# A change to a kernel

A Trainium2 kernel in raw Bass. Each change is traced through the code before it is run; then its result is given, and at the end why.

## The inputs

From the reference program:

~~~python
D_MODEL = 1024
BATCH = 1
SEQ = 512
DEPTH = 1
N_META = 16
CONV_WIDTH = 3
D_CONV = D_MODEL
CONV_GROUPS = 16
SB_HEAD_DIM = 64
SB_HEADS = 16
D_ATTN = SB_HEADS * SB_HEAD_DIM
N_BRANCH = 2
D_IN = 3 * D_CONV + 3 * D_ATTN + N_BRANCH * D_MODEL
D_FF = 2816
Q_BLOCK = 128
RMS_EPS = 1e-6
CHUNK = 64
SSM_WIDTH = 1024
SSM_GROUP = 16
SSM_GROUPS = SSM_WIDTH // SSM_GROUP
SSM_STATE = 64
DT_MIN = 1e-3
DT_MAX = 1e-1
MLA_HEADS = 16
QK_NOPE = 64
QK_ROPE = 32
V_HEAD = 64
Q_LORA = 256
KV_LORA = 256
MLA_WIDTH = MLA_HEADS * V_HEAD
ROPE_BASE = 10000.0
EPS = 1e-6
IN_SPLITS = (SSM_WIDTH, SSM_WIDTH, Q_LORA, KV_LORA, QK_ROPE, MLA_WIDTH, D_MODEL, D_MODEL)
IN_WIDTH = sum(IN_SPLITS)
_drawn_inputs = setup_inputs
def setup_inputs(seed=0):
    out = dict(first_inputs(seed))
    for name, value in second_inputs(seed + 1).items():
        if name != "x":
            out[name + "_2"] = value
    return out
def setup_inputs(seed=0):
    import zlib
    import numpy as np
    out = dict(_drawn_inputs(seed))
    spreads = {}
    factors = {'b_gate': 8.0,
     'b_ada_2': 6.686,
     'g_pre_2': 8.0,
     'ssm_log_dt_2': 34.12,
     'ssm_a_re_2': 64.0,
     'ssm_a_im_2': 24.296,
     'ssm_b_re_2': 36.664,
     'ssm_b_im_2': 37.4,
     'ssm_c_re_2': 35.4,
     'ssm_c_im_2': 37.784,
     'b_glu_2': 62.835,
     'g_q_norm_2': 8.0,
     'g_kv_norm_2': 8.0,
     'g_post_2': 50.31}
    for name, (base, spread) in spreads.items():
        noise = np.random.default_rng([zlib.crc32(name.encode()), seed]).standard_normal(out[name].shape)
        drawn = base * np.exp(spread * noise) if base else spread * noise
        out[name] = __import__('jax').numpy.asarray(drawn.astype(out[name].dtype))
    for name, factor in factors.items():
        out[name] = (out[name] * factor).astype(out[name].dtype)
    return out
~~~

## The kernel

This version passes the check below. Parts that the changes do not touch are left out, as marked.

~~~python
from contextlib import ExitStack
import concourse.bass as bass
from concourse import mybir
import numpy as np
F32 = mybir.dt.float32
F32R = mybir.dt.float32r
I32 = mybir.dt.int32
ALU = mybir.AluOpType
ACT = mybir.ActivationFunctionType
AX = mybir.AxisListType
P = 128
D = 1024
# ... lines 13 to 15 left out
L1 = META + SEQ
HALF = L1 // 2
# ... lines 18 to 59 left out
SCORE = 1440
DIAGONAL = [(0, P), (512 + 80, P), (1024, P), (1296, P), (1008, META)]
KPAD = 5 * P
# ... lines 63 to 65 left out
SUB = 8
# ... lines 67 to 102 left out
def as_lin(x):
    return x if isinstance(x, Lin) else Lin(x)
def val(x):
    return as_lin(x).value
# ... lines 107 to 129 left out
def halves(ap):
    return ap.rearrange("p (h t) -> p h t", h=2)
def build(nc, weights, cond, params, tokens, bmat, cmat, positions, out):
    ctx = ExitStack()
    with ctx:
        def sem(name):
            return ctx.enter_context(nc.semaphore(name))
        BASE = 16512
        def sb(name, shape, offset, dt=F32):
            return nc.alloc_sbuf_tensor_at(name, shape, dt, offset=BASE + offset)
        UNIT = DT * L1 * 4
        WH = sb("WH", [P, SPLIT, JOB], 0, F32R)
        WL = sb("WL", [P, SPLIT, JOB], 16384, F32R)
        WR = sb("WR", [P, RAW, JOB], 32768)
        U = [40960 + UNIT * k for k in range(9)]
        def act_tile(name, unit, dt=F32R):
            return sb(name, [P, DT * L1], U[unit], dt)
        XH, XL = act_tile("XH", 0), act_tile("XL", 1)
        YH, YL = act_tile("YH", 2), act_tile("YL", 3)
        OH, OL = act_tile("OH", 4), act_tile("OL", 5)
        MH, ML = act_tile("MH", 6), act_tile("ML", 7)
        H = act_tile("H", 2, F32)
        F = act_tile("F", 3, F32)
        FH = sb("FH", [P, FT * SEQ], U[3], F32R)
        FL = sb("FL", [P, FT * SEQ], U[3] + FT * SEQ * 4, F32R)
        F2 = sb("F2", [P, DT * SEQ], U[0])
        X0 = act_tile("X0", 2, F32)
        A0 = U[6]
        LH = sb("LH", [P, SCORE], A0, F32R)
        LL = sb("LL", [P, SCORE], A0 + 4 * SCORE, F32R)
# ... lines 160 to 173 stand in the diff
        VT = sb("VT", [P, L1], M1 + 2112)
        CV = sb("CV", [P, L1], M1 + 4224)
# ... lines 176 to 181 stand in the diff
        STAGE = sb("STAGE", [P, 2, P], M2 + 1024)
        NTRI = sb("NTRI", [P, P], M2 + 2048, F32R)
        NONE = sb("NONE", [P, P], M2 + 2560, F32R)
        CR = sb("CR", [P, 16], M2 + 3072)
        CHL = sb("CHL", [P, DT, 2], M2 + 3136, F32R)
        MST = sb("MST", [48, P], M2 + 1024)
        NP = params.shape[1]
        PRM = sb("PRM", [P, NP], M2 + 3360)
        M3 = -(-(M2 + 3360 + NP * 4) // 32) * 32
        MB = sb("MB", [P, 24], M3)
        GG = sb("GG", [P, 16], M3 + 96)
        MROW = sb("MROW", [P, 4 * P], M3 + 160)
        assert M3 + 160 + 2048 <= 212800
        V = [40960 + 16384 * k for k in range(9)]
        assert V[8] == 172032
        def tile2(name, unit, dt=F32R):
            return sb(name, [P, DT * S2], V[unit], dt)
        X2H, X2L = tile2("X2H", 0), tile2("X2L", 1)
        US = sb("US", [P, GROUPS, NC], V[2])
        SZS = tile2("SZS", 3, F32)
        YG = tile2("YG", 4, F32)
        OMH, OML = tile2("OMH", 0), tile2("OML", 1)
        OM = tile2("OM", 6, F32)
        SGM = tile2("SGM", 7, F32)
# ... lines 206 to 215 left out
        SA1 = sb("SA1", [P, L1], M1 + 4224)
# ... lines 217 to 237 left out
        place, at6 = places(V[6], M1)
# ... lines 239 to 247 left out
        PWI = place("PWI", [P, PAIRS, SUB + 1])
        RVR = place("RVR", [P, PAIRS, SUB])
        RVI = place("RVI", [P, PAIRS, SUB])
# ... lines 251 to 288 left out
        RO = place("RO", [P, S2])
# ... lines 290 to 305 left out
        J = [nc.alloc_psum_tensor(f"J{s}", [P, 1024], F32) for s in range(2)]
        Z = nc.alloc_psum_tensor("Z", [P, 1536], F32)
        ZT = nc.alloc_psum_tensor("ZT", [P, 512], F32)
        PTB = [Z[:, 1024:1536], ZT[:]]
        YP = Z[:, 1024:1536]
        JV = [halves(j[:])[:, :, 0:HALF] for j in J]
        JK = [halves(j[:])[:, :, 0:HALFK] for j in J]
        def sums(half):
            return halves(Z[:, 0:1024])[:, :, 0:half]
        g_pre, g_mix, g_pref, g_ffn, b_gate, cw_mix, cw_ffn = (PARAM[k] for k in (
            "g_pre_mix", "g_post_mix", "g_pre_ffn", "g_post_ffn", "b_gate", "conv_w_mix", "conv_w_ffn"))
        (a_bada, a_gpre2, a_gpost2, a_glat, a_bglu, a_are, a_aim, a_ldt, a_d, a_inv, a_sgn) = (PARAM[k] for k in (
            "b_ada", "g_pre_2", "g_post_2", "g_lat", "b_glu", "a_re", "a_im", "log_dt", "ssm_d", "inv_freq", "sign"))
        in_landed = sem("in_landed")
        x_landed = sem("x_landed")
        h_landed = sem("h_landed")
        w_landed = [sem(f"w_landed{s}") for s in range(RAW)]
        w_hi = sem("w_hi")
        w_lo = sem("w_lo")
        job_done = sem("job_done")
        read_out = [sem(f"read_out{s}") for s in range(2)]
        consts = sem("consts")
        const_r = sem("const_r")
        zeroed = sem("zeroed")
        zeroed_act = sem("zeroed_act")
        c_lo = sem("c_lo")
        sq_done = sem("sq_done")
        sq_summed = sem("sq_summed")
        r_step = sem("r_step")
        r_ready = sem("r_ready")
        xf_ready = sem("xf_ready")
        xh_ready = sem("xh_ready")
        xl_ready = sem("xl_ready")
        t_ready = sem("t_ready")
        h_ready = sem("h_ready")
        qk_hi = sem("qk_hi")
        z_done = sem("z_done")
        soft_step = sem("soft_step")
        sp_ready = sem("sp_ready")
        lf_masked = sem("lf_masked")
        lf_hi = sem("lf_hi")
        lf_lo = sem("lf_lo")
        cum_done = sem("cum_done")
        a_exp = sem("a_exp")
        a_masked = sem("a_masked")
        a_hi = sem("a_hi")
        a_lo = sem("a_lo")
        pv_done = sem("pv_done")
        o_hi = sem("o_hi")
        vt_done = sem("vt_done")
        v_hi = sem("v_hi")
        conv_step = sem("conv_step")
        y_hi = sem("y_hi")
        y_lo = sem("y_lo")
        gate_step = sem("gate_step")
        mf_ready = sem("mf_ready")
        m_hi = sem("m_hi")
        m_lo = sem("m_lo")
        u_copied = sem("u_copied")
        fconv_step = sem("fconv_step")
        gelu_done = sem("gelu_done")
        f_hi = sem("f_hi")
        f_lo = sem("f_lo")
# ... lines 369 to 446 left out
        def _(sp):
# ... lines 448 to 507 left out
            def load_us(half):
                for k in range(2):
                    sp.wait_ge(u_stored[k], val(16 * (2 * half + 2)))
                g = slice(half * GROUPS // 2, (half + 1) * GROUPS // 2)
# ... lines 512 to 588 left out
        def _(pe):
            def job(n, t, xh, xl, ready=None, before=0, start=0, half=HALF):
# ... lines 591 to 595 left out
                for k in range(8):
                    w = slice(k * P, (k + 1) * P)
# ... lines 598 to 605 left out
            def real(n, t):
# ... lines 607 to 609 left out
                for k in range(8):
                    w = slice(k * P, (k + 1) * P)
# ... lines 612 to 631 left out
                pe.wait_ge(mod_landed, 16)
                pe.transpose(ZT[:, 0:48], MST[:], IDENT[0:48, 0:48]).then_inc(mod_turned, 1)
            def sum_squares(q, first, last, half=HALF):
                q = as_lin(q)
                pe.wait_ge(sq_done, val(q + 1))
                for h in range(2):
                    mm = pe.matmul(Z[:, 512 * h:512 * h + half], ONES[:],
                                   SQ[:, q % 2, h * half:(h + 1) * half], start=first, stop=last,
                                   skip_group_check=True)
                mm.then_inc(sq_summed, 1)
            def last_squares(q, half=HALF):
                for first, src, ready, count in ((True, SA1, sq_summed, q), (False, SQ[:, q % 2], sq_done, q + 1)):
                    pe.wait_ge(ready, val(count))
                    for h in range(2):
                        mm = pe.matmul(Z[:, 512 * h:512 * h + half], ONES[:], src[:, h * half:(h + 1) * half],
                                       start=first, stop=not first, skip_group_check=True)
                mm.then_inc(sq_summed, 1)
            pe.wait_ge(consts, 3)
            for m in range(DT):
                sum_squares(Q_PRE + m, m == 0, m == DT - 1)
            def scores(h):
                h = as_lin(h)
                r = slice(64 * (h % 2), 64 * (h % 2) + 64)
                if positive(h):
# ... lines 656 to 665 stand in the diff
                pe.wait_ge(lf_lo, val(h + 1))
                for kt, t0, w, c in PIECES:
                    for jt, u0, v, d in PIECES:
                        a, b = max(t0, u0, P * jt), min(t0 + w, u0 + v)
                        if jt < kt or a >= b:
                            continue
                        for ls in (LH, LL):
                            mm = pe.matmul(Z[:, c + a - t0:c + b - t0], (NTRI if jt == kt else NONE)[:],
                                           ls[:, d + a - u0:d + b - u0], start=False, stop=True,
                                           skip_group_check=True)
                mm.then_inc(cum_done, 1)
            def values(h, t):
                h, t = as_lin(h), as_lin(t)
                pe.wait_ge(read_out[slot(t)], nth(t))
                pe.wait_ge(a_lo, val(h + 1))
                o = J[t % 2]
                parts = [(kt, max(t0, P * kt, x), min(t0 + w, x + HALF), c - t0)
                         for x in (0, HALF) for kt, t0, w, c in PIECES
                         if max(t0, P * kt, x) < min(t0 + w, x + HALF)]
                seen = set()
                for kt, a, b, c in parts:
                    half = a // HALF
                    at = 512 * half - HALF * half
                    for vs, ps in ((VH, AH), (VH, AL), (VL, AH)):
                        mm = pe.matmul(o[:, at + a:at + b], vs[:, kt * P:(kt + 1) * P], ps[:, c + a:c + b],
                                       start=half not in seen, stop=True, skip_group_check=True)
                        seen.add(half)
                mm.then_inc(pv_done, 1)
            def turn_values(t):
                t = as_lin(t)
                pe.wait_ge(read_out[slot(t)], nth(t))
                for kt in range(5):
                    w = min(P, L1 - kt * P)
                    mm = pe.transpose(J[t % 2][0:w, P * kt:P * (kt + 1)], VT[:, kt * P:kt * P + w], IDENT[:])
# ... lines 700 to 706 stand in the diff
                job(n, t + 4, XH, XL)
                pe.wait_ge(read_out[slot(t + 1)], nth(t + 1) + 1)
                pe.wait_ge(read_out[slot(t + 2)], nth(t + 2) + 1)
                scores(h)
                if m.base or m.reg is not None:
                    values(h - 1, t + 5)
                job(n + 1, t + 6, XH, XL)
                turn_values(t + 7)
                ada(n + 2, 2 * P, True, False, m)
                ada(n + 3, 2 * P, False, True, m)
                job(n + 4, t + 8, XH, XL)
                accumulate(h)
                job(n + 5, t + 9, XH, XL)
                scores(h + 1)
                pe.wait_ge(read_out[slot(t + 7)], nth(t + 7) + 1)
                values(h, t + 10)
                if last:
                    job(n + 6, t + 11, XH, XL, start=LIVE, half=HALFK)
                    job(n + 7, t + 12, XH, XL, start=LIVE, half=HALFK)
                else:
                    job(n + 6, t + 11, XH, XL)
                    job(n + 7, t + 12, XH, XL)
                accumulate(h + 1)
            job(N_MIX, T_MIX + 1, XH, XL, xl_ready)
# ... lines 731 to 758 left out
            for m in range(DT):
                t = T_DOWN + m
                pe.wait_ge(read_out[slot(t)], nth(t))
                for k in range(FT):
                    b = FT * m + k
                    n, w = N_DOWN + b // 8, slice(b % 8 * P, (b % 8 + 1) * P)
# ... lines 765 to 780 left out
            def sum_squares2(q, first, last):
                q = as_lin(q)
                pe.wait_ge(sq_done, val(q + 1))
                pe.matmul(Z[:, 0:S2], ONES[:], SQ[:, q % 2, 0:S2], start=first, stop=last,
                          skip_group_check=True).then_inc(sq_summed, 1)
            def job2(n, t, xh, xl, ready=None, before=0):
# ... lines 787 to 790 left out
                for k in range(8):
                    w = slice(k * P, (k + 1) * P)
# ... lines 793 to 803 left out
            def half_rows(x):
                return slice(64 * x, 64 * x + 64)
            def states_in(m):
# ... lines 807 to 818 left out
                for g in range(GT):
                    pr, r = g // 2, half_rows(g % 2)
                    for x, (bb, cp) in enumerate(((BBR, CPR[m % 2]), (BBI, CPI[m % 2]))):
                        at = 512 * (g % 2) + P * (g // 2)
                        mm = pe.matmul(J[(t + 1) % 2][0:GP, at:at + P], bb[r, PT_ * m + pr],
                                       cp[r, pr, 0:SUB].rearrange("p i q -> p (i q)"),
                                       start=x == 0, stop=False, skip_group_check=True)
                    mm = pe.matmul(J[(t + 1) % 2][0:GP, at:at + GP], IDENT[r, r.start:r.start + GP], DD[r, GT * m + g],
                                   start=False, stop=True, skip_group_check=True)
# ... lines 828 to 830 left out
                for g in range(GT):
                    pr, r = g // 2, half_rows(g % 2)
                    for x in range(2):
                        at = 512 * (m % 2) + PT_ * NC * x + NC * pr
                        mm = pe.matmul(Z[r, at:at + NC], BT[:, x, P * pr + 64 * (g % 2):P * pr + 64 * (g % 2) + 64],
                                       US[:, GT * m + g], start=True, stop=True, skip_group_check=True)
                mm.then_inc(b_done, 1)
            def turn_y(m):
# ... lines 839 to 841 left out
                for i in range(SUB):
                    for x in range(2):
                        r = half_rows(x)
                        mm = pe.matmul(ZT[r, NC * i:NC * (i + 1)], YT[r, i].rearrange("p a q -> p (a q)"), IDENT[r, r],
                                       start=True, stop=True, skip_group_check=True)
                mm.then_inc(yt_turned, 1)
            for m in range(DT):
# ... lines 849 to 858 left out
                for a in range(PT_):
                    for g in (a, a + PT_):
                        pe.matmul(YP[half_rows(g // PT_), P * a:P * (a + 1)], US[:, GT * m + g], TK[m % 2][:, g],
                                  start=a == 0, stop=False, skip_group_check=True)
                pe.wait_ge(s_ready, val(m + 1))
                for odd in range(2):
                    for x, (cp, st) in enumerate(((CPR[m % 2], SR[m % 2]), (CPI[m % 2], SI[m % 2]))):
                        for g in (odd, PT_ + 1 - odd, odd + 2, PT_ + 3 - odd):
                            pr, r, at = g // 2, half_rows(g % 2), P * (g % PT_)
                            mm = pe.matmul(YP[half_rows(g // PT_), at:at + P], st[r, pr, 0:NC],
                                           cp[r, pr, 1:SUB + 1].rearrange("p i q -> p (i q)"),
                                           start=False, stop=x == 1, skip_group_check=True)
# ... lines 871 to 885 left out
            def attend(m):
                n, t, h = N_ATT + 4 * m, T_ATT + 8 * m, 2 * m
                s = n % SPLIT
                def gate(j, first, last):
# ... lines 890 to 894 left out
                    for k in range(first, last):
                        w = slice(k * P, (k + 1) * P)
# ... lines 897 to 901 left out
                def up(j, turn, xh, xl):
                    pe.wait_ge(read_out[slot(turn)], nth(turn))
                    for k in range(LATT):
                        w = slice((LATT * j + k) * P, (LATT * j + k + 1) * P)
# ... lines 906 to 918 left out
                def score(u):
# ... lines 920 to 922 left out
                    for a, (qs, ks) in enumerate(((Q2H, K2H), (Q2H, K2L), (Q2L, K2H))):
                        mm = pe.matmul(Z[:, 512 * (u % 2):512 * (u % 2) + P * (i + 1)], qs[x][:, P * i:P * (i + 1)],
                                       ks[x][:, 0:P * (i + 1)], start=a == 0, stop=a == 2, skip_group_check=True)
# ... lines 926 to 934 left out
                def values2(x):
# ... lines 936 to 938 left out
                    for j in range(4):
                        for a, (vs, ps) in enumerate(((V2H, PTH), (V2H, PTL), (V2L, PTH))):
                            mm = pe.matmul(J[(t + 6 + x) % 2][:, P * j:S2], vs[:, P * j:P * (j + 1)],
                                           ps[:, j, P * j:], start=(j == 0 and a == 0), stop=(j == 3 and a == 2),
                                           skip_group_check=True)
# ... lines 944 to 957 left out
                def z_m(first, last):
                    for k in range(first, last):
                        w = slice(k * P, (k + 1) * P)
# ... lines 961 to 992 left out
            repeat(pe, DT, 2, merge)
            for m in range(DT):
                job2(N_OUT2 + m, T_OUT2 + m, M2H, M2L, m2_lo if m == 0 else None)
            pe.wait_ge(sq_summed, Q_POST2 + DT - 1)
            pe.matmul(Z[:, 0:S2], ONES[:], SA2[:], start=True, stop=False, skip_group_check=True)
            sum_squares2(Q_POST2 + DT - 1, False, True)
        @block.scalar
        def _(act):
            def split_hi(n):
                n = as_lin(n)
                if n.base >= N_LAST:
                    return
                act.wait_ge(w_landed[n % RAW], val(16 * (n // RAW) + 16))
                if positive(n - SPLIT + 1):
                    act.wait_ge(job_done, val(n - SPLIT + 1))
                act.activation(WH[:, n % SPLIT, :], WR[:, n % RAW, :], ACT.Copy).then_inc(w_hi, 1)
            def square(q, src, half=HALF):
                q = as_lin(q)
                if positive(q - 1):
                    act.wait_ge(sq_summed, val(q - 1))
                act.activation(halves(SQ[:, q % 2, 0:2 * half]), src, ACT.Square).then_inc(sq_done, 1)
            def job_result(t, n):
                act.wait_ge(job_done, val(as_lin(n) + 1))
                return JV[as_lin(t) % 2]
# ... lines 1017 to 1023 stand in the diff
            for m in range(DT):
                if m % 2 == 0:
                    act.wait_ge(x_landed, 16 * (DT // 2))
                square(Q_PRE + m, halves(X0[:, m * L1:(m + 1) * L1]))
            for n in range(SPLIT - 2):
                split_hi(n)
            def root(e, width=L1):
                r = RB[:, e % 2, 0:width]
# ... lines 1032 to 1037 stand in the diff
            split_hi(SPLIT - 2)
            split_hi(SPLIT - 1)
            def q_hi(m, t, n):
                m = as_lin(m)
# ... lines 1042 to 1051 stand in the diff
            def softplus(h):
                h = as_lin(h)
                act.wait_ge(z_done, val(h + 1))
                if positive(h):
                    act.wait_ge(a_lo, val(h))
                act.activation(E[:], Z[:, 0:SCORE], ACT.Abs).then_inc(soft_step, 1)
                act.wait_ge(soft_step, val(3 * h + 1))
                act.activation(E[:], E[:], ACT.Exp, scale=-1.0).then_inc(soft_step, 1)
                act.wait_ge(soft_step, val(3 * h + 2))
                act.activation(E[:], E[:], ACT.Ln, bias=1.0).then_inc(soft_step, 1)
            def fail_hi(h):
                h = as_lin(h)
                act.wait_ge(lf_masked, val(len(DIAGONAL) * (h + 1)))
                if positive(h):
                    act.wait_ge(cum_done, val(h))
                act.activation(LH[:], E[:], ACT.Copy).then_inc(lf_hi, 1)
            def weight_exp(h):
                h = as_lin(h)
                act.wait_ge(cum_done, val(h + 1))
                act.wait_ge(lf_lo, val(h + 1))
                act.activation(E[:], Z[:, 0:SCORE], ACT.Exp).then_inc(a_exp, 1)
            def weight_hi(h):
                h = as_lin(h)
                act.wait_ge(a_masked, val(len(DIAGONAL) * (h + 1)))
# ... lines 1076 to 1078 left out
            def head_out(h, m, t):
                h = as_lin(h)
                r = slice(64 * (h % 2), 64 * (h % 2) + 64)
                act.wait_ge(pv_done, val(h + 1))
                act.activation(halves(OH[r, cols(m * L1, L1)]), JV[as_lin(t) % 2][r], ACT.Copy).then_inc(o_hi, 1)
            def mix(m, last=False):
# ... lines 1085 to 1094 left out
                act.activation(halves(VT[:]), src, ACT.Copy).then_inc(read_out[(t + 4) % 2], 1)
# ... lines 1096 to 1103 left out
                act.activation(halves(CT[:]), src, ACT.Copy).then_inc(read_out[(t + 6) % 2], 1)
# ... lines 1105 to 1127 left out
            def gates(m):
                n = N_GATE + 4 * m
                first = m.base == 0 and m.reg is None
                for j, g in enumerate((CT, CV)):
# ... lines 1132 to 1139 left out
                    act.activation(halves(g[:, 0:KEPT]), JK[as_lin(t) % 2], ACT.Sigmoid,
# ... lines 1141 to 1155 left out
            for m in range(DT):
# ... lines 1157 to 1160 left out
                act.activation(halves(F[:, m * L1 + LIVE:(m + 1) * L1]), JK[t % 2], ACT.Copy)
                square(Q_MIX + m, JK[t % 2], HALFK)
            def pre_norm_hi(q, e, count):
                for m in range(DT):
                    act.wait_ge(h_ready, val(count * DT + m + 1))
                    square(q + m, halves(H[:, m * L1 + LIVE:(m + 1) * L1]), HALFK)
# ... lines 1167 to 1173 left out
            def up(i):
# ... lines 1175 to 1179 left out
                act.activation(halves(PP[:, 0:KEPT]), JK[as_lin(t) % 2], ACT.Copy).then_inc(read_out[t % 2], 1)
# ... lines 1181 to 1189 left out
            for m in range(DT):
# ... lines 1191 to 1199 left out
                square(Q_FFN + m, halves(J[t % 2][:, 0:SEQ]), HALFS)
# ... lines 1201 to 1216 left out
            for m in range(DT):
# ... lines 1218 to 1229 left out
                if m == 2:
                    act.wait_ge(trig_in, 3)
                    act.activation(SM[6][:], SM[2][:], ACT.Sin).then_inc(trig_out, 1)
                    act.activation(SM[7][:], SM[2][:], ACT.Sin, scale=0.5).then_inc(trig_out, 1)
# ... lines 1234 to 1266 left out
            for k in range(4):
# ... lines 1268 to 1273 left out
                if k == 2:
                    act.wait_ge(trig_in, 4)
                    act.activation(TAB[:], TAB[:], ACT.Sin, scale=PRM[:, a_sgn:a_sgn + 1]).then_inc(trig_out, 1)
            act.wait_ge(pattern, 6)
            for x in range(2):
                act.activation(Q2H[x][96:P], PAT[96:P, 0], ACT.Copy)
                act.activation(Q2L[x][96:P], PAT[96:P, 0], ACT.Copy, scale=0.0)
                act.activation(K2H[x][96:P], PAT[96:P, 1], ACT.Copy, scale=MASKED)
                act.activation(K2L[x][96:P], PAT[96:P, 0], ACT.Copy, scale=0.0).then_inc(kr_hi, 1)
# ... lines 1283 to 1294 left out
            def attend(m):
# ... lines 1296 to 1311 left out
                def exponent(u):
# ... lines 1313 to 1316 left out
                    act.activation(PB[:, u % 2, 0:P * (i + 1)], Z[:, 512 * (u % 2):512 * (u % 2) + P * (i + 1)],
                                   ACT.Exp, scale=SCALE2, bias=NM[:, u:u + 1], accum_out=SU[:, u:u + 1])\
# ... lines 1319 to 1355 left out
            for m in range(DT):
                s = slice(m * S2, (m + 1) * S2)
# ... lines 1358 to 1397 left out
        def _(dve):
            def split_lo(n):
# ... lines 1400 to 1403 left out
                dve.tensor_tensor(WL[:, n % SPLIT, :], WR[:, n % RAW, :], WH[:, n % SPLIT, :].bitcast(F32),
                                  ALU.subtract).then_inc(w_lo, 1)
            def low(dst, src, hi):
                return dve.tensor_tensor(dst, src, hi.bitcast(F32), ALU.subtract)
# ... lines 1408 to 1412 left out
            low(CHL[:, :, 1], CR[:].rearrange("p (k x) -> p k x", x=2)[:, :, 1], CHL[:, :, 1]).then_inc(c_lo, 1)
            def root(e, last, half=HALF):
                dve.wait_ge(sq_summed, val(last))
                r = RB[:, e % 2, 0:2 * half]
                dve.tensor_scalar(halves(r), sums(half), 1.0 / D, EPS, ALU.mult, ALU.add).then_inc(r_step, 1)
                dve.wait_ge(r_step, val(2 * e + 1))
                dve.reciprocal(r, r).then_inc(r_step, 1)
                dve.wait_ge(r_ready, val(e + 1))
                return r
            def normed(src, g, e, r, count, start=0):
                def normed_lo(k):
                    s = slice(k * L1 + start, (k + 1) * L1)
                    dve.wait_ge(xh_ready, val(count * DT + k + 1))
                    low(XL[:, s], [CT, VT][k % 2][:, 0:L1 - start], XH[:, s]).then_inc(xl_ready, 1)
                for m in range(DT):
                    if m >= 2:
                        dve.wait_ge(xl_ready, val(count * DT + m - 1))
                    dve.scalar_tensor_tensor(out=[CT, VT][m % 2][:, 0:L1 - start], in0=src[:, m * L1 + start:(m + 1) * L1],
                                             scalar=PRM[:, g + m:g + m + 1],
                                             in1=r, op0=ALU.mult, op1=ALU.mult).then_inc(xf_ready, 1)
                    if m:
                        normed_lo(m - 1)
                normed_lo(DT - 1)
            for n in range(SPLIT - 2):
                split_lo(n)
            r = root(0, Q_PRE + DT)
            normed(X0, g_pre, 0, r, 0)
            split_lo(SPLIT - 2)
# ... lines 1441 to 1452 stand in the diff
            def softplus(h):
                h = as_lin(h)
                dve.wait_ge(soft_step, val(3 * h + 3))
                dve.scalar_tensor_tensor(out=E[:], in0=Z[:, 0:SCORE], scalar=0.0, in1=E[:],
                                         op0=ALU.max, op1=ALU.add).then_inc(sp_ready, 1)
            def fail_lo(h):
                h = as_lin(h)
                dve.wait_ge(lf_hi, val(h + 1))
                low(LL[:], E[:], LH[:]).then_inc(lf_lo, 1)
            def weight_lo(h):
                h = as_lin(h)
                dve.wait_ge(a_hi, val(h + 1))
                low(AL[:], E[:], AH[:]).then_inc(a_lo, 1)
            def head_out(h, m, t):
                h, t = as_lin(h), as_lin(t)
                r = slice(64 * (h % 2), 64 * (h % 2) + 64)
                dve.wait_ge(o_hi, val(h + 1))
                low(halves(OL[r, cols(m * L1, L1)]), JV[t % 2][r], halves(OH[r, cols(m * L1, L1)]))\
                    .then_inc(read_out[t % 2], 1)
            def mix(m, last=False):
                n, t, h = N_MIX + 2 + 8 * m, T_MIX + 10 * m, 2 * m
                later = m.base or m.reg is not None
                dve.nop().then_inc(read_out[(t + 3) % 2], 1)
                split_lo(n + 3)
# ... lines 1477 to 1487 left out
                low(VL[:, 0:4 * P], J[(t + 7) % 2][:, 0:4 * P], VH[:, 0:4 * P])
                low(VL[0:META, 4 * P:], J[(t + 7) % 2][0:META, 4 * P:5 * P], VH[0:META, 4 * P:])\
# ... lines 1490 to 1498 left out
                dve.tensor_tensor(halves(PP[:, 2:]), JV[(t + 8) % 2], halves(CT[:]), ALU.mult)\
# ... lines 1500 to 1507 left out
                dve.tensor_tensor(halves(CT[:]), JV[(t + 9) % 2], halves(CV[:]), ALU.mult)\
# ... lines 1509 to 1512 left out
                low(YL[:, cols(m * L1, L1)], CT[:], YH[:, cols(m * L1, L1)]).then_inc(y_lo, 1)
# ... lines 1514 to 1519 left out
            def taps(m, w, tiles, step, width=L1, first=2):
                cv = CV[:, 0:width]
                for k in range(3):
                    tap = PRM[:, cols(w + (2 - k) * tiles + m, 1)]
                    src = PP[:, first - k:first - k + width]
                    if k == 0:
                        dve.tensor_scalar(cv, src, tap, None, ALU.mult).then_inc(step, 1)
                    else:
                        dve.scalar_tensor_tensor(out=cv, in0=src, scalar=tap, in1=cv,
                                                 op0=ALU.mult, op1=ALU.add).then_inc(step, 1)
# ... lines 1530 to 1532 left out
            def gates(m):
# ... lines 1534 to 1546 left out
                dve.tensor_tensor(halves(VT[:, 0:KEPT]), JK[tc % 2], halves(CT[:, 0:KEPT]), ALU.mult)\
# ... lines 1548 to 1555 left out
                dve.tensor_tensor(halves(PP[:, 2:2 + KEPT]), JK[td % 2], halves(CV[:, 0:KEPT]), ALU.mult)\
# ... lines 1557 to 1559 left out
                dve.tensor_tensor(PP[:, 2:2 + KEPT], PP[:, 2:2 + KEPT], VT[:, 0:KEPT], ALU.add).then_inc(mf_ready, 1)
                dve.wait_ge(m_hi, val(m + 1))
                low(ML[:, cols(m * L1 + LIVE, KEPT)], PP[:, 2:2 + KEPT], MH[:, cols(m * L1 + LIVE, KEPT)]).then_inc(m_lo, 1)
# ... lines 1563 to 1574 left out
            def add_normed(f, stride, g, r, count, start):
                for m in range(DT):
                    s = slice(m * L1 + start, (m + 1) * L1)
# ... lines 1578 to 1580 left out
                    dve.scalar_tensor_tensor(out=tmp, in0=f[:, (m + 1) * stride - (L1 - start):(m + 1) * stride],
                                             scalar=PRM[:, g + m:g + m + 1], in1=r,
                                             op0=ALU.mult, op1=ALU.mult).then_inc(t_ready, 1)
                    dve.wait_ge(t_ready, val(count * DT + m + 1))
                    dve.tensor_tensor(H[:, s], H[:, s], tmp, ALU.add).then_inc(h_ready, 1)
# ... lines 1586 to 1591 left out
            def up(i):
# ... lines 1593 to 1603 left out
                dve.tensor_tensor(CT[:, 0:SEQ], J[(t + 1) % 2][:, 0:SEQ], VT[:, 0:SEQ], ALU.mult)\
                   .then_inc(read_out[(t + 1) % 2], 1)
                dve.wait_ge(f_hi, val(i + 1))
                low(FL[:, cols(i * SEQ, SEQ)], CT[:, 0:SEQ], FH[:, cols(i * SEQ, SEQ)]).then_inc(f_lo, 1)
# ... lines 1608 to 1618 left out
            def link(ins):
                steps[0] += 1
                ins.then_inc(setup, 1)
                dve.wait_ge(setup, steps[0])
            def mul(o, x, y):
                link(dve.tensor_tensor(o, x, y, ALU.mult))
            def add(o, x, y, op=ALU.add):
                link(dve.tensor_tensor(o, x, y, op))
            def cmul(o_r, o_i, a_r, a_i, b_r, b_i, t1, t2):
                mul(t1, a_r, b_r)
                mul(t2, a_i, b_i)
                add(o_r, t1, t2, ALU.subtract)
                mul(t1, a_r, b_i)
                mul(t2, a_i, b_r)
                add(o_i, t1, t2)
            def reduce_angle(x, n):
                link(dve.tensor_scalar(n, x, float(1 / (2 * np.pi)), MAGIC, ALU.mult, ALU.add))
                link(dve.tensor_scalar(n, n, MAGIC, None, ALU.subtract))
                for part in (TURN1, TURN2, TURN3):
                    link(dve.scalar_tensor_tensor(out=x, in0=n, scalar=-part, in1=x, op0=ALU.mult, op1=ALU.add))
# ... lines 1639 to 1641 left out
            link(dve.tensor_tensor(MB[:], ZT[:, 0:24], PRM[:, a_bada:a_bada + 24], ALU.add))
            link(dve.tensor_tensor(MB[:], MB[:], ZT[:, 24:48], ALU.add))
            link(dve.scalar_tensor_tensor(out=GG[:, 0:8], in0=MB[:, 8:16], scalar=1.0, in1=PRM[:, a_gpre2:a_gpre2 + 8],
                                          op0=ALU.add, op1=ALU.mult))
            link(dve.tensor_tensor(GG[:, 8:16], MB[:, 16:24], PRM[:, a_gpost2:a_gpost2 + 8], ALU.mult))
            def root2(e, last, count):
                dve.wait_ge(sq_summed, val(last))
                r = RB[:, e % 2, 0:S2]
                dve.tensor_scalar(r, Z[:, 0:S2], 1.0 / count, EPS, ALU.mult, ALU.add).then_inc(r_step, 1)
# ... lines 1651 to 1656 left out
            def low2(m):
                dve.wait_ge(xh_ready, val(2 * DT + m + 1))
                s = slice(m * S2, (m + 1) * S2)
                dve.scalar_tensor_tensor(out=X2L[:, s], in0=[CT, VT][m % 2][:, 0:S2], scalar=MB[:, m:m + 1],
                                         in1=X2H[:, s].bitcast(F32), op0=ALU.add, op1=ALU.subtract).then_inc(xl_ready, 1)
            for m in range(DT):
                if m >= 2:
                    dve.wait_ge(xl_ready, val(2 * DT + m - 1))
                dve.scalar_tensor_tensor(out=[CT, VT][m % 2][:, 0:S2], in0=H[:, m * L1 + META:(m + 1) * L1],
                                         scalar=GG[:, m:m + 1], in1=r, op0=ALU.mult, op1=ALU.mult).then_inc(xf_ready, 1)
# ... lines 1667 to 1680 left out
            for m in range(DT):
# ... lines 1682 to 1685 left out
                if m == 2:
                    dve.wait_ge(trig_out, 4)
                    mul(cs, sh, sh)
                    link(dve.tensor_scalar(cs, cs, -2.0, 1.0, ALU.mult, ALU.add))
# ... lines 1690 to 1696 left out
                    add(den, t1, t2)
                    link(dve.reciprocal(den, den))
                    link(dve.tensor_scalar(nr, ar, 1.0, None, ALU.subtract))
                    mul(t1, nr, are)
                    mul(t2, ai, aim)
                    add(fr, t1, t2)
# ... lines 1703 to 1705 left out
                    add(fi, t1, t2, ALU.subtract)
                    mul(fi, fi, den)
                if m == 3:
# ... lines 1709 to 1712 left out
                    link(dve.tensor_scalar(NCI[:], CM[:, 1], -1.0, None, ALU.mult))
                if m == 4:
# ... lines 1715 to 1724 left out
                    for j in range(SUB):
                        dve.tensor_copy(RVR[:, :, j], PWR[:, :, SUB - 1 - j])
                        ins = dve.tensor_copy(RVI[:, :, j], PWI[:, :, SUB - 1 - j])
                    ins.then_inc(pow_ready, 1)
# ... lines 1729 to 1731 left out
            for x in range(2):
                r, w = slice(64 * x, 64 * x + 64), [64, GROUPS, GP]
                dve.tensor_tensor(DD[r], IDENT[r, 64 * x:64 * x + GP].unsqueeze(1).to_broadcast(w),
                                  PRM[r, a_d:a_d + GROUPS].unsqueeze(2).to_broadcast(w),
                                  ALU.mult).then_inc(dd_ready, 1)
# ... lines 1737 to 1753 left out
            def states(m):
                ps = slice(PT_ * m, PT_ * (m + 1))
# ... lines 1756 to 1763 left out
                br, bi = (Z[:, 512 * (m % 2) + PT_ * NC * x:512 * (m % 2) + PT_ * NC * (x + 1)]
# ... lines 1765 to 1767 left out
                add(VR[:], V1[:], V2[:])
                mul(V1[:], bi, wc)
                mul(V2[:], br, ws)
                add(VI[:], V1[:], V2[:], ALU.subtract)
                flat = [x[:].rearrange("p a c -> p (a c)") for x in (MT, VR, VI, V1, V2)]
                link(dve.tensor_tensor_scan(flat[3], flat[0], flat[1], 0.0, ALU.mult, ALU.add))
                link(dve.tensor_tensor_scan(flat[4], flat[0], flat[2], 0.0, ALU.mult, ALU.add))
# ... lines 1775 to 1778 left out
                add(SR[m % 2][:, :, 1:], VR[:], VI[:], ALU.subtract)
                mul(VR[:], V1[:], ws)
                mul(VI[:], V2[:], wc)
                dve.tensor_tensor(SI[m % 2][:, :, 1:], VR[:], VI[:], ALU.add).then_inc(s_ready, 1)
# ... lines 1783 to 1789 left out
            for k in range(4):
# ... lines 1791 to 1793 left out
                if k == 1:
                    dve.wait_ge(pos_landed, 16)
                    link(dve.tensor_copy(TAB[:], POSI[:]))
                    link(dve.tensor_scalar(TAB[:], TAB[:], PRM[:, a_inv:a_inv + 1], None, ALU.mult))
                    reduce_angle(TAB[:], R2[:])
                    dve.nop().then_inc(trig_in, 1)
            def low_lat(k):
                dve.wait_ge(xh_ready, val(3 * DT + k + 1))
                s = slice(k % LATT * S2, (k % LATT + 1) * S2)
                low((LQL, LKL)[k // LATT][:, s], [CT, VT][k % 2][:, 0:S2], (LQH, LKH)[k // LATT][:, s]).then_inc(xl_ready, 1)
            def latent(first, r):
                for k in range(first, first + LATT):
                    if k >= 2:
                        dve.wait_ge(xl_ready, val(3 * DT + k - 1))
                    dve.scalar_tensor_tensor(out=[CT, VT][k % 2][:, 0:S2], in0=LATF[:, k * S2:(k + 1) * S2],
                                             scalar=PRM[:, a_glat + k:a_glat + k + 1], in1=r,
                                             op0=ALU.mult, op1=ALU.mult).then_inc(xf_ready, 1)
                for k in range(first, first + LATT):
                    low_lat(k)
            def rope(src):
                dve.tensor_tensor(RO[0:64], src[64:P], TAB[64:P], ALU.mult)
                return dve.tensor_tensor(R2[0:64], src[0:64], TAB[0:64], ALU.mult)
# ... lines 1816 to 1818 left out
            link(dve.tensor_scalar(TAB[0:64], R2[0:64], -2.0, 1.0, ALU.mult, ALU.add))
# ... lines 1820 to 1822 left out
            dve.tensor_tensor(RO[0:64], RO[0:64], R2[0:64], ALU.add).then_inc(rope_ready, 1)
# ... lines 1824 to 1826 left out
            for x in range(2):
                ins = low(K2L[x][64:96], RO[0:32], K2H[x][64:96])
            ins.then_inc(kr_ready, 1)
            dve.wait_ge(kr_ready, 1)
            def attend(m):
# ... lines 1832 to 1838 left out
                dve.tensor_tensor(RO[0:64], RO[0:64], R2[0:64], ALU.add).then_inc(rope_ready, 1)
                dve.wait_ge(rope_hi, val(h + 4))
                for x in range(2):
                    ins = low(Q2L[x][64:96], RO[32 * x:32 * x + 32], Q2H[x][64:96])
                ins.then_inc(q_ready, 1)
                dve.wait_ge(q_top, val(h + 2))
                for x in range(2):
                    ins = low(Q2L[x][0:64], J[(t + 1) % 2][64 * x:64 * x + 64, 0:S2], Q2H[x][0:64])
                ins.then_inc(read_out[(t + 1) % 2], 1)
                dve.wait_ge(k_hi, val(m + 1))
                for x in range(2):
                    ins = low(K2L[x][0:64], J[t % 2][64 * x:64 * x + 64, 0:S2], K2H[x][0:64])
                ins.then_inc(read_out[t % 2], 1)
                split_lo(n + 3)
                dve.wait_ge(q_ready, val(m + 1))
                def peak(u):
                    g, i = 8 * m + u, u % 4
                    dve.wait_ge(s_done, val(g + 1))
                    dve.reduce_max(MX[:, u:u + 1], Z[:, 512 * (u % 2):512 * (u % 2) + P * (i + 1)], AX.X)\
                       .then_inc(mx_ready, 1)
                    dve.wait_ge(mx_ready, val(g + 1))
                    dve.tensor_scalar(NM[:, u:u + 1], MX[:, u:u + 1], -SCALE2, None, ALU.mult).then_inc(nm_ready, 1)
                def normalise(u):
# ... lines 1862 to 1866 left out
                    dve.tensor_scalar(p, p, RC[:, u:u + 1], None, ALU.mult).then_inc(pn_ready, 1)
                def weights_lo(u):
                    g, i = 8 * m + u, u % 4
                    dve.wait_ge(pt_hi, val(g + 1))
                    low(PTL[:, 0:i + 1, P * i:P * (i + 1)],
                        PTB[u % 2][:, 0:P * (i + 1)].rearrange("p (j s) -> p j s", s=P),
                        PTH[:, 0:i + 1, P * i:P * (i + 1)]).then_inc(pt_lo, 1)
                def gated(x):
                    r = slice(64 * x, 64 * x + 64)
                    dve.wait_ge(pv2_done, val(h + x + 1))
                    dve.wait_ge(read_out[slot(t + 5)], nth(t + 5) + 1)
                    dve.tensor_tensor(OM[r, cols(m * S2, S2)], J[(t + 6 + x) % 2][r, 0:S2], VZ[r], ALU.mult)\
# ... lines 1879 to 1886 left out
                low(V2L[:], J[(t + 4) % 2][:, 0:S2], V2H[:]).then_inc(read_out[(t + 4) % 2], 1)
# ... lines 1888 to 1900 left out
            for m in range(DT):
                s = slice(m * S2, (m + 1) * S2)
                dve.wait_ge(yg_hi, val(m + 1))
                low(YGL[:, s], YG[:, s], YGH[:, s]).then_inc(yg_lo, 1)
            def glu(m):
# ... lines 1906 to 1912 left out
                dve.scalar_tensor_tensor(out=G1[:], in0=J[(t + 1) % 2][:, 0:S2], scalar=PRM[:, cols(a_bglu + m, 1)],
                                         in1=G2[:], op0=ALU.add, op1=ALU.mult).then_inc(glu_step, 1)
                dve.wait_ge(glu_step, val(2 * m + 1))
                dve.nop().then_inc(read_out[(t + 1) % 2], 1)
                dve.tensor_tensor(G1[:], G1[:], SZS[:, cols(m * S2, S2)], ALU.mult).then_inc(glu_step, 1)
                dve.wait_ge(ys_hi, val(m + 1))
                low(YSL[:, cols(m * S2, S2)], G1[:], YSH[:, cols(m * S2, S2)]).then_inc(ys_lo, 1)
                dve.wait_ge(om_hi, val(m + 1))
                low(OML[:, cols(m * S2, S2)], OM[:, cols(m * S2, S2)], OMH[:, cols(m * S2, S2)]).then_inc(om_lo, 1)
            repeat(dve, DT, 2, glu)
            def merge(m):
# ... lines 1924 to 1929 left out
                dve.tensor_tensor(G3[:], J[t % 2][:, 0:S2], G2[:], ALU.mult).then_inc(read_out[t % 2], 1)
# ... lines 1931 to 1934 left out
                dve.tensor_tensor(G4[:], J[(t + 1) % 2][:, 0:S2], G1[:], ALU.mult).then_inc(read_out[(t + 1) % 2], 1)
                dve.wait_ge(read_out[slot(t + 1)], nth(t + 1) + 1)
                dve.wait_ge(read_out[slot(t)], nth(t) + 1)
                dve.tensor_tensor(G4[:], G4[:], G3[:], ALU.add).then_inc(m2_ready, 1)
                dve.wait_ge(m2_hi, val(m + 1))
                low(M2L[:, cols(m * S2, S2)], G4[:], M2H[:, cols(m * S2, S2)]).then_inc(m2_lo, 1)
# ... lines 1941 to 1947 left out
            for m in range(DT):
                s = slice(m * S2, (m + 1) * S2)
                link(dve.scalar_tensor_tensor(out=F3[:, s], in0=F3[:, s], scalar=GG[:, 8 + m:9 + m], in1=r,
                                              op0=ALU.mult, op1=ALU.mult))
                dve.tensor_tensor(F3[:, s], F3[:, s], RES[:, s], ALU.add).then_inc(fin, 1)
        @block.gpsimd
        def _(pool):
            pool.memset(STAGE[:], 1.0).then_inc(zeroed_pool, 1)
# ... lines 1956 to 1958 left out
            pool.affine_select(out=STAGE[:, 0, :], in_=STAGE[:, 0, :], compare_op=ALU.is_ge, fill=0.0,
# ... lines 1960 to 1975 left out
            def gather_squares(q, total, width):
                for m in range(1, DT - 1):
# ... lines 1978 to 1980 left out
                    pool.tensor_tensor(total[:, 0:width], SQ[:, q % 2, 0:width] if m == 1 else total[:, 0:width],
                                       SQ[:, (q + m) % 2, 0:width], ALU.add).then_inc(sq_summed, 2 if m == 1 else 1)
# ... lines 1983 to 1985 left out
            def link(ins):
                steps[0] += 1
                ins.then_inc(pool_step, 1)
                pool.wait_ge(pool_step, steps[0])
            def tt(o, x, y, op=ALU.mult):
# ... lines 1991 to 1997 left out
            def turned(o_r, o_i, a_r, a_i, b_r, b_i, t1, t2):
                link(tt(t1, a_r, b_r))
                link(tt(t2, a_i, b_i))
                link(tt(o_r, t1, t2, ALU.subtract))
                link(tt(t1, a_r, b_i))
                link(tt(t2, a_i, b_r))
                link(tt(o_i, t1, t2, ALU.add))
# ... lines 2005 to 2022 left out
            for m in range(DT):
                ps = slice(PT_ * m, PT_ * (m + 1))
# ... lines 2025 to 2032 left out
                link(tt(BPR[:], k1, k2, ALU.subtract))
                link(tt(k1, bbr, ri))
                link(tt(k2, bbi, rr))
                tt(BPI[:], k1, k2, ALU.add).then_inc(bp_ready, 1)
# ... lines 2037 to 2044 left out
                link(tt(CPR[m % 2][:], K1[:], K2[:], ALU.add))
                link(tt(K1[:], nci, pr))
                link(tt(K2[:], cr, pi))
                tt(CPI[m % 2][:], K1[:], K2[:], ALU.subtract).then_inc(cp_ready, 1)
# ... lines 2049 to 2148 left out
~~~

## The check

Each version is built for the chip and then run in the instruction-level simulator with its race detector on. The run must end, and the outputs must be finite and agree with the reference within bounds. A version can fail by a data race, a semaphore race, a deadlock, NaN or inf, wrong values, a read of memory that it has not written, or a refusal by the build. The simulator fills memory that was never written with NaN and refuses most reads of bytes that still belong to an earlier tile.

## Change 1, to the kernel above

~~~diff
--- before.py
+++ after.py
@@ -160,14 +160,13 @@
         AH = sb("AH", [P, SCORE], A0 + 8 * SCORE, F32R)
         AL = sb("AL", [P, SCORE], A0 + 12 * SCORE, F32R)
         A1 = A0 + 16 * SCORE
-        QH = sb("QH", [P, L1], A1, F32R)
-        QL = sb("QL", [P, L1], A1 + 2112, F32R)
+        QS = [sb("QS0", [P, L1], A1, F32R), sb("QS1", [P, L1], A1 + 2112, F32R)]
         VH = sb("VH", [P, 5 * P], A1 + 4224, F32R)
         VL = sb("VL", [P, 5 * P], A1 + 6784, F32R)
         assert A1 + 9344 <= U[8]
         M0 = U[8]
         E = sb("E", [P, SCORE], M0)
-        KH = sb("KH", [P, KPAD], M0 + 4 * SCORE, F32R)
+        KS0 = sb("KS0", [P, KPAD], M0 + 4 * SCORE, F32R)
         KL = sb("KL", [P, KPAD], M0 + 4 * SCORE + 2560, F32R)
         M1 = M0 + 4 * SCORE + 5120
         CT = sb("CT", [P, L1], M1)
@@ -176,6 +175,7 @@
         PP = sb("PP", [P, L1 + 2], M1 + 6336)
         RB = sb("RB", [P, 2, L1], M1 + 8480)
         SQ = sb("SQ", [P, 2, L1], M1 + 12704)
+        KS = [KS0, sb("KS1", [P, KPAD], M1 + 12704, F32R)]
         M2 = M1 + 16928
         IDENT = sb("IDENT", [P, P], M2)
         ONES = sb("ONES", [P, P], M2 + 512)
@@ -656,10 +656,12 @@
                     pe.wait_ge(a_exp, val(h))
                 banks = set()
                 for kt, t0, w, c in PIECES:
-                    for ks, qs in ((KH, QH), (KH, QL), (KL, QH)):
-                        mm = pe.matmul(Z[:, c:c + w], ks[r, kt * P:(kt + 1) * P], qs[r, t0:t0 + w],
-                                       start=c // 512 not in banks, stop=True, skip_group_check=True)
-                        banks.add(c // 512)
+                    k = slice(kt * P, (kt + 1) * P)
+                    mm = pe.matmul(Z[:, c:c + w], KS[h % 2][:, k], QS[h % 2][:, t0:t0 + w],
+                                   start=c // 512 not in banks, stop=True, skip_group_check=True)
+                    banks.add(c // 512)
+                    mm = pe.matmul(Z[:, c:c + w], KL[r, k], QS[h % 2][r, t0:t0 + w],
+                                   start=False, stop=True, skip_group_check=True)
                 mm.then_inc(z_done, 1)
             def accumulate(h):
                 h = as_lin(h)
@@ -700,7 +702,7 @@
                 mm.then_inc(vt_done, 1)
             pe.wait_ge(c_lo, 1)
             pe.wait_ge(const_r, 2)
-            pe.wait_ge(zeroed_act, 2)
+            pe.wait_ge(zeroed_act, 3)
             pe.wait_ge(zeroed, 2)
             def mix(m, last=False):
                 n, t, h = N_MIX + 2 + 8 * m, T_MIX + 10 * m, 2 * m
@@ -1017,7 +1019,7 @@
             act.wait_ge(consts, 3)
             act.activation(NTRI[:], STAGE[:, 0, :], ACT.Copy, scale=-1.0).then_inc(const_r, 1)
             act.activation(NONE[:], STAGE[:, 1, :], ACT.Copy, scale=-1.0).then_inc(const_r, 1)
-            act.activation(KH[:, L1:], STAGE[:, 1, 0:KPAD - L1], ACT.Copy, scale=0.0).then_inc(zeroed_act, 1)
+            act.activation(KS0[:, L1:], STAGE[:, 1, 0:KPAD - L1], ACT.Copy, scale=0.0).then_inc(zeroed_act, 1)
             act.activation(KL[:, L1:], STAGE[:, 1, 0:KPAD - L1], ACT.Copy, scale=0.0).then_inc(zeroed_act, 1)
             act.wait_ge(in_landed, 32)
             act.activation(CHL[:].rearrange("p k x -> p (k x)"), CR[:], ACT.Copy).then_inc(w_hi, 1)
@@ -1032,6 +1034,7 @@
                 act.wait_ge(r_step, val(2 * e + 2))
                 act.activation(r, r, ACT.Sqrt).then_inc(r_ready, 1)
             root(0)
+            act.activation(KS[1][:, L1:], STAGE[:, 1, 0:KPAD - L1], ACT.Copy, scale=0.0).then_inc(zeroed_act, 1)
             for m in range(DT):
                 act.wait_ge(xf_ready, val(m + 1))
                 act.activation(XH[:, m * L1:(m + 1) * L1], [CT, VT][m % 2][:], ACT.Copy).then_inc(xh_ready, 1)
@@ -1042,10 +1045,14 @@
                 src = job_result(t, n)
                 if positive(2 * m):
                     act.wait_ge(z_done, val(2 * m))
-                act.activation(halves(QH[:]), src, ACT.Copy, scale=0.125).then_inc(qk_hi, 1)
+                act.activation(halves(QS[0][0:64]), src[0:64], ACT.Copy, scale=0.125)
+                act.activation(halves(QS[1][64:P]), src[64:P], ACT.Copy, scale=0.125).then_inc(qk_hi, 1)
             def k_hi_(t, n):
                 src = job_result(t, n)
-                act.activation(halves(KH[:, 0:L1]), src, ACT.Copy).then_inc(qk_hi, 1)
+                act.activation(halves(KS[0][0:64, 0:L1]), src[0:64], ACT.Copy)
+                act.activation(halves(KS[1][64:P, 0:L1]), src[64:P], ACT.Copy)
+                act.activation(halves(KS[0][64:P, 0:L1]), src[0:64], ACT.Copy)
+                act.activation(halves(KS[1][0:64, 0:L1]), src[64:P], ACT.Copy).then_inc(qk_hi, 1)
             q_hi(0, T_MIX + 1, N_MIX)
             split_hi(SPLIT)
             k_hi_(T_MIX + 2, N_MIX + 1)
@@ -1441,12 +1448,16 @@
             split_lo(SPLIT - 1)
             def q_lo(m, t):
                 dve.wait_ge(qk_hi, val(2 * m + 1))
-                dve.scalar_tensor_tensor(out=halves(QL[:]), in0=JV[as_lin(t) % 2], scalar=0.125,
-                                         in1=halves(QH[:]).bitcast(F32),
-                                         op0=ALU.mult, op1=ALU.subtract).then_inc(read_out[as_lin(t) % 2], 1)
+                for x in range(2):
+                    r, other = slice(64 * x, 64 * x + 64), slice(64 - 64 * x, P - 64 * x)
+                    ins = dve.scalar_tensor_tensor(out=halves(QS[x][other]), in0=JV[as_lin(t) % 2][r], scalar=0.125,
+                                                   in1=halves(QS[x][r]).bitcast(F32), op0=ALU.mult, op1=ALU.subtract)
+                ins.then_inc(read_out[as_lin(t) % 2], 1)
             def k_lo(m, t):
                 dve.wait_ge(qk_hi, val(2 * m + 2))
-                low(halves(KL[:, 0:L1]), JV[as_lin(t) % 2], halves(KH[:, 0:L1])).then_inc(read_out[as_lin(t) % 2], 1)
+                low(halves(KL[0:64, 0:L1]), JV[as_lin(t) % 2][0:64], halves(KS[0][0:64, 0:L1]))
+                low(halves(KL[64:P, 0:L1]), JV[as_lin(t) % 2][64:P], halves(KS[1][64:P, 0:L1]))\
+                    .then_inc(read_out[as_lin(t) % 2], 1)
             q_lo(0, T_MIX + 1)
             split_lo(SPLIT)
             k_lo(0, T_MIX + 2)
~~~

### Trace

1. Hunks in order.
 - Allocations: QH/QL become QS[0], QS[1] at A1 and A1+2112. KH is renamed KS0. KS[1] is new at M1+12704, the address of SQ.
 - `scores`: three matmuls per piece become two, one over 128 rows (KS, QS) and one over 64 rows (KL, QS).
 - PE waits `zeroed_act` for 3 instead of 2.
 - ACT: KS0's pad is renamed, and a third pad write, to KS[1], follows `root(0)`.
 - `q_hi` becomes two writes and `k_hi_` four, each with one `qk_hi` increment on the last.
 - DVE: `q_lo` writes the other half of each QS, and `k_lo` is split in two.

2. Space. KPAD is 640, so KS[1] takes 2560 bytes from M1+12704. SQ is 2 × 528 × 4 = 4224 bytes, which ends at M1+16928 = M2, so KS[1] ends at M1+15264. RB starts at M1+8480 and also takes 4224 bytes, ending exactly at M1+12704. The new tensor therefore overlaps only SQ among the printed buffers, and nothing grows.

3. Is the mathematics kept? For head 0 the rows are:
 - KS[0][0:64] = src[0:64] and KS[0][64:P] = src[0:64];
 - QS[0][0:64] = Q high and QS[0][64:P] = Q low, since for x=0 `other` is 64:128.

 The 128-row product is KH·QH + KH·QL, and `KL[r, k]` against `QS[h % 2][r, ...]` adds KL·QH. For head 1, KS[1] holds src[64:P] in both halves, QS[1][64:P] is high, and `other` = slice(0, 64) is low. The same three terms result, with the 0.125 factor in both Q parts. Copying one source through ACT.Copy twice gives equal high parts.

4. Start flags. The first 128-row matmul of a piece has `start=c // 512 not in banks`, then the bank is added. The KL matmul has start=False and the same output columns and 128 partitions, so it adds. A second piece in a bank starts with clear bits on its own columns and overwrites. Operand shapes are 128×128 stationary with w moving columns, then 64 rows at 0 or 64 as before. Could the mixed heights run concurrently into one bank? The Trainium skill's tensor engine page says weights are pulled ahead when the row groups don't conflict or when the load targets the background weight buffer, and that MATMULs start and complete in order. A 128-row matmul occupies every row group, so it shares row groups with its KL neighbour.

5. Does every row and column read have a writer? QS columns 0..527 are written by `q_hi` (one half) and `q_lo` (other half). KS columns 0..527 are written in all four halves by `k_hi_`. Columns 528..639, read for kt=4, are zeroed over all partitions in KS0, KL and KS[1]. `pe.wait_ge(zeroed_act, 3)` covers the three printed increments. ACT is a strict FIFO, and the third increment sits on the last of the three.

6. Does the KS[1] pad write collide with SQ's readers? The pad is bytes 2112..2559 of SQ, inside SQ[:, 1]. PE reads that slot in `sum_squares(Q_PRE + m, ...)` for odd m, the last being m=7. DVE's `root(0, Q_PRE + DT)` waits for all `sq_summed` counts, then produces `r_step` 1 and 2. ACT's `root(0)` waits `r_step` for 2, and the pad activation is issued afterwards. The chain PE → DVE → ACT orders it. Placed beside the other two pads, it would have preceded the squares; here it follows them.

7. Does that order deadlock? PE's wait for 3 stands after its eight `sum_squares` and before `job(N_MIX, ...)`. The increment needs those sums, DVE's root, and ACT's earlier squares and splits 0..SPLIT-3. None of the printed lines needs a projection job, so the loop is open.

8. STAGE is now read later. MST shares M2+1024, so could it overwrite the ones first? MST holds the 48-row result that PE transposes after `mod_landed`. Modulation work is traced by `ada` inside `mix`, behind PE's wait for `zeroed_act`. The load of MST itself is left out; the printed order puts its inputs after the new read.

9. Overwriting QS and KS in a later trip, m=3. `q_hi` waits z_done ≥ 6, meaning heads 0..5 have finished scores. `k_hi_` follows on ACT. `q_lo` waits qk_hi ≥ 7 and `k_lo` ≥ 8, so the DVE writes inherit the z_done wait. At m=0 the waits are 1 and 2, and no earlier reader of QS exists. KS[1][64:P, 0:L1] also overwrites SQ bytes, behind step 6's chain.

10. Are the writes complete before PE reads? `q_lo` and `k_lo` put `read_out` on their last instruction, and PE waits `read_out[slot(t + 1)]` and `read_out[slot(t + 2)]` one further before `scores(h)`. `k_lo` was released by the fourth `k_hi_` copy, so KS is complete too. `scores(h + 1)` comes later on the same queue.

11. PSUM access. DVE reads J of t+1 only after `qk_hi`, so ACT has left that bank. ACT then reads t+2, the other J tensor, in different banks. PE's next write waits `read_out` from the final DVE instruction.

12. Legality. `q_lo` takes one PSUM and one SBUF input on the same partitions, with output 64 partitions away. The printed `low(Q2L[x][0:64], J[...][64 * x:64 * x + 64, ...], ...)` already shifts halves. The two ACT cross-half copies have starts at 0 and 64. The two-SBUF-input hang condition needs two SBUF tensor inputs, absent here.

13. When does SQ come back? `square(Q_MIX + m, JK[...])` writes it after the mix and gate phases. It reads the output projection's J, whose jobs PE runs after the last `scores(15)`; MATMULs complete in order. The waits right before it are left out, though that result cannot be read without its job. No printed line uses SQ during mix.

14. Weighing. No fault was followed to a failure. The riskiest access is KS[1] over SQ, closed early by `act.wait_ge(r_step, val(2 * e + 2))` and later by the output jobs behind the scores. The remaining risk is an unseen use of SQ or STAGE. The version is expected to pass.

Verdict before the run: it passes the check (chance of passing: 87 in 100).

### Result

The version passed the check.

## Why change 1 passed

A near version failed with a data race:

~~~text
PsumBankConflict: PSUM bank conflict (core 0): DVE READ(J0) and the earlier Activation READ(J0) both use PSUM bank 0, partitions 0-31, and nothing orders them: the earlier instruction is Activation instruction #33 and engine DVE is only synchronized with Activation instructions through #32.
Prior Instruction I-7351 : ACT Activation out=[dt.float32r@KS0_75_set+40960:[[640, 64], [1, 528]]] in=[dt.float32@J0_set:[[1024, 64], [512, 2], [1, 264]], 0, 1, 0] func=ActivationFunctionType.Copy 
[cut]
~~~

From that version to this one:

~~~diff
--- before.py
+++ after.py
@@ -340,5 +340,4 @@
         h_ready = sem("h_ready")
         qk_hi = sem("qk_hi")
-        k_both = sem("k_both")
         z_done = sem("z_done")
         soft_step = sem("soft_step")
@@ -1052,7 +1051,7 @@
                 src = job_result(t, n)
                 act.activation(halves(KS[0][0:64, 0:L1]), src[0:64], ACT.Copy)
-                act.activation(halves(KS[1][64:P, 0:L1]), src[64:P], ACT.Copy).then_inc(qk_hi, 1)
+                act.activation(halves(KS[1][64:P, 0:L1]), src[64:P], ACT.Copy)
                 act.activation(halves(KS[0][64:P, 0:L1]), src[0:64], ACT.Copy)
-                act.activation(halves(KS[1][0:64, 0:L1]), src[64:P], ACT.Copy).then_inc(k_both, 1)
+                act.activation(halves(KS[1][0:64, 0:L1]), src[64:P], ACT.Copy).then_inc(qk_hi, 1)
             q_hi(0, T_MIX + 1, N_MIX)
             split_hi(SPLIT)
@@ -1458,5 +1457,4 @@
                 dve.wait_ge(qk_hi, val(2 * m + 2))
                 low(halves(KL[0:64, 0:L1]), JV[as_lin(t) % 2][0:64], halves(KS[0][0:64, 0:L1]))
-                dve.wait_ge(k_both, val(m + 1))
                 low(halves(KL[64:P, 0:L1]), JV[as_lin(t) % 2][64:P], halves(KS[1][64:P, 0:L1]))\
                     .then_inc(read_out[as_lin(t) % 2], 1)
~~~

The easiest place to break is PSUM, not SBUF. `k_hi_` now has ACT read one J tensor four times, and `k_lo` has DVE read the same banks. The line that keeps them apart is `act.activation(KS[1][0:64, 0:L1], src[64:P], ACT.Copy).then_inc(qk_hi, 1)` (halves omitted): the increment is on the last copy, so `dve.wait_ge(qk_hi, val(2 * m + 2))` releases both `low` calls only after all four reads.

In the near version the increment was on the second copy. The first `low`, on `JV[...][0:64]`, could start while the third copy, into `KS[0][64:P, 0:L1]`, still read `src[0:64]`. The message shows that copy: its output starts at KS0+40960, which is 64 rows of 640, and DVE is synchronized with ACT only through #32 while the reader is #33. `k_both` guarded only the second `low`. The DVE instruction is cut off; it is likely the first `low`.

The rule comes from the message and from the Trainium skill's PSUM page: ScalarE and VectorE may not touch one bank and 32-partition quadrant at once, read against read included, and the chip raises an error and mostly returns wrong data. The near version on a chip: not run.

The trace in hindsight. The forecast was right. Step 10 holds the deciding fact ("`k_lo` was released by the fourth `k_hi_` copy") but uses it only for KS being complete. Step 11 orders DVE's read of J for t+1, then says ACT reads "t+2, the other J tensor"; it never asks about `k_lo` reading t+2 against the four copies, the place the near version fails.

Step 8's doubt closes by bytes: MST occupies M2+1024 to M2+1536, while the pad reads `STAGE[:, 1, ...]`, which starts at M2+1536. Its order of the MST load, and step 13's later use of SQ, rested on left-out lines; the pass settles the second for the checker. Step 6's odd m assumes an even Q_PRE, not printed.

To carry over. When a PSUM tile gains extra reads on one engine and another engine reads the same bank and quadrant too, check that what the second engine waits for covers the last of those reads (here the increment is on it), even though both sides only read.
